# A change to a kernel

A Trainium2 kernel in Tile. Each change is traced through the code before it is run; then its result is given, and at the end why.

## The inputs

From the reference program:

~~~python
D_MODEL = 2048
BATCH = 1
SEQ = 256
DEPTH = 1
CHUNK = 64
SSD_HEAD_DIM = 64
SSD_INNER = D_MODEL
SSD_HEADS = SSD_INNER // SSD_HEAD_DIM
SSD_GROUPS = 8
SSD_HEADS_PER_GROUP = SSD_HEADS // SSD_GROUPS
SSD_STATE = 128
CONV_WIDTH = 4
XBC_DIM = SSD_INNER + 2 * SSD_GROUPS * SSD_STATE
S5_WIDTH = D_MODEL // 2
S5_GROUP_CH = 16
S5_GROUPS = S5_WIDTH // S5_GROUP_CH
S5_STATE = 64
N_EXPERT_GROUPS = 4
EXPERTS_PER_GROUP = 8
N_EXPERTS = N_EXPERT_GROUPS * EXPERTS_PER_GROUP
TOP_K_INNER = 2
EXPERT_FF = D_MODEL // 4
MOE_BLOCK = 128
IN_SIZES = (SSD_INNER, XBC_DIM, SSD_HEADS, S5_WIDTH, 2 * D_MODEL)
IN_DIM = sum(IN_SIZES)
IN_SPLITS = tuple(int(s) for s in np.cumsum(IN_SIZES)[:-1])
RMS_EPS = 1e-6
kernel_name = "hybrid_ssd_s5_hmoe_block"
~~~

The reference program's inputs, by name, type and shape:

~~~text
x: float32 [1, 256, 2048]
norm_mix_w: float32 [1, 2048]
w_in: float32 [1, 2048, 11296]
conv_w: float32 [1, 4, 4096]
conv_b: float32 [1, 4096]
dt_bias: float32 [1, 32]
a_log: float32 [1, 32]
d_ssd: float32 [1, 32]
norm_ssd_w: float32 [1, 2048]
w_a_up: float32 [1, 2048, 2048]
s5_lambda_re: float32 [1, 64, 64]
s5_lambda_im: float32 [1, 64, 64]
s5_log_dt: float32 [1, 64]
s5_b_re: float32 [1, 64, 64, 16]
s5_b_im: float32 [1, 64, 64, 16]
s5_c_re: float32 [1, 64, 16, 64]
s5_c_im: float32 [1, 64, 16, 64]
s5_d: float32 [1, 1024]
w_glu: float32 [1, 1024, 1024]
w_b_up: float32 [1, 1024, 2048]
gate_b: float32 [1, 4096]
w_out: float32 [1, 2048, 2048]
norm_ffn_w: float32 [1, 2048]
w_route_group: float32 [1, 2048, 4]
b_route_group: float32 [1, 4]
w_route_expert: float32 [1, 2048, 32]
b_route_expert: float32 [1, 32]
w_exp_gate: float32 [1, 32, 2048, 512]
w_exp_up: float32 [1, 32, 2048, 512]
w_exp_down: float32 [1, 32, 512, 2048]
norm_final_w: float32 [2048]
~~~

## The kernel

This version passes the check below. Parts that the changes do not touch are left out, as marked.

~~~python
import math
from collections import deque
import numpy as np
import concourse.bass as bass
import concourse.tile as tile
from concourse import mybir
F32 = mybir.dt.float32
F32R = mybir.dt.float32r
AF = mybir.ActivationFunctionType
ALU = mybir.AluOpType
PSUM = bass.MemoryType.PSUM
DRAM = bass.MemoryType.DRAM
P = 128
T = 256
DM = 2048
KT = DM // P
# ... lines 17 to 25 left out
CW2 = float(np.float32(TWO_PI - CW1) // np.float32(2.0 ** -21) * np.float32(2.0 ** -21))
CW3 = TWO_PI - CW1 - CW2
EPS = 1e-6
TWO_PI_DN = float(np.nextafter(np.float32(TWO_PI), np.float32(0)))
NE = 32
CONST_COLS = {}
def make_consts():
    parts, off = [], 0
    def add(name, a):
        nonlocal off
# ... lines 36 to 40 left out
        parts.append(b)
    p = np.arange(P)
    tri = (p[None, :] >= p[:, None])
    add("ident", np.eye(P))
    add("mask", np.concatenate([tri, np.ones((P, P)), tri], 1))
    add("iota", np.broadcast_to(np.arange(T), (P, T)))
    add("below", p[:, None] < p[None, :])
# ... lines 48 to 52 left out
    return np.concatenate(parts, 1)
# ... lines 54 to 62 left out
def hybrid_block(tc, A, cst_d, out_d, dbg=None, upto="all", cap=64):
    nc = tc.nc
    V, S, PE, SP, G = nc.vector, nc.scalar, nc.tensor, nc.sync, nc.gpsimd
    dbg = dbg or {}
    opened = []
    def dump(name, ap, dst=None):
        if name in dbg:
            SP.dma_start(out=dbg[name] if dst is None else dst(dbg[name]), in_=ap)
    def pool(name, bufs=1, side="left", space=None):
        kw = {"reuse_waits": "tile"} if space is None else {"space": space}
        p = tc.tile_pool(name=name, bufs=bufs, side=side, **kw)
        opened.append(p)
        return p, p.__enter__()
    def close(p):
        opened.remove(p)
        p.__exit__(None, None, None)
    x_d = A["x"][0]
    w_in = A["w_in"][0]
    const_m, const = pool("const", side="right")
    wp_m, wp = pool("wp", side="left")
    ps_m, ps = pool("ps", side="left", space=PSUM)
    dr_m, dr = pool("dr", space=DRAM)
    def psA(shape, name):
        return ps.tile(shape, F32, tag="mm", name=name, bufs=2)
    def psB(shape, name, tag, bufs):
        return ps.tile(shape, F32, tag=tag, name=name, bufs=bufs)
    cst = const.tile([P, CONSTS.shape[1]], F32, name="cst")
    def C(name, rows=P):
        o, n = CONST_COLS[name]
        return cst[:rows, o:o + n]
    ident = C("ident")
    iota = C("iota")
    UW = 4
# ... lines 96 to 102 stand in the diff
    class Stream:
        def __init__(self):
            self.units = []
            self.raw = {}
            self.wh = {}
            self.split = {}
            self.nl = 0
            self.nh = 0
            self.ns = 0
        def load(self):
            if self.nl >= len(self.units):
                return
            u = self.units[self.nl]
            t = wp.tile([P, UW, 512], F32, name="raw", bufs=RAWB)
            SP.dma_start(out=t, in_=u["w"][u["k0"] * P:(u["k0"] + UW) * P, u["c0"]:u["c0"] + 512]
                         .rearrange("(k p) n -> p k n", p=P))
            self.raw[self.nl] = t
            self.nl += 1
        def hi_next(self):
            i, h = divmod(self.nh, 2)
            if i >= len(self.units):
                return
            wh = wp.tile([P, 2, 512], F32R, name="wh", bufs=WHB)
            S.activation(wh, self.raw[i][:, 2 * h:2 * h + 2], AF.Copy)
            self.wh[self.nh] = wh
            self.nh += 1
        def lo_next(self):
            i, h = divmod(self.ns, 2)
            if i >= len(self.units):
                return
            wl = wp.tile([P, 2, 512], F32R, name="wl", bufs=WLB)
            wh = self.wh.pop(self.ns)
            V.tensor_tensor(wl, self.raw[i][:, 2 * h:2 * h + 2], wh.bitcast(F32), op=ALU.subtract)
            self.split[self.ns] = (wh, wl)
            if h == 1:
                del self.raw[i]
            self.ns += 1
    st = Stream()
    def add_block(w, c0, kt, hi, lo, evac, mode="w", before=None):
        for k0 in range(0, kt, UW):
            st.units.append(dict(w=w, c0=c0, k0=k0, first=(k0 == 0), last=(k0 + UW == kt), hi=hi, lo=lo,
                                 evac=evac, mode=mode, before=before if k0 == 0 else None))
    cur = {}
    late = {}
    def mm_half(hh):
        i, h = divmod(hh, 2)
        u = st.units[i]
        if u["first"] and h == 0:
            cur["ps"] = psA([P, 4, T] if u["mode"] == "w" else [P, 2, 512], "acc")
        acc = cur["ps"]
        wh, wl = st.split.pop(hh)
        for k2 in range(2):
# ... lines 155 to 157 left out
            lk = u["last"] and h == 1 and k2 == 1
            if u["mode"] == "w":
                for cb in range(4):
                    cs = slice(cb * P, cb * P + P)
                    PE.matmul(acc[:, cb], wh[:, k2, cs], hi, start=fk and cb % 2 == 0, stop=False,
                              skip_group_check=True)
                    PE.matmul(acc[:, cb], wh[:, k2, cs], lo, start=False, stop=False,
                              skip_group_check=True)
                    PE.matmul(acc[:, cb], wl[:, k2, cs], hi, start=False, stop=lk,
                              skip_group_check=True)
            else:
                for tb in range(2):
                    ts = slice(tb * P, tb * P + P)
                    PE.matmul(acc[:, tb], hi[:, ts], wh[:, k2], start=fk, stop=False)
                    PE.matmul(acc[:, tb], lo[:, ts], wh[:, k2], start=False, stop=False)
                    PE.matmul(acc[:, tb], hi[:, ts], wl[:, k2], start=False, stop=lk)
        return acc if u["last"] and h == 1 else None
    hT_m, hTp = pool("hT", side="left")
    hTh = hTp.tile([P, KT, T], F32R, name="hTh")
    hTl = hTp.tile([P, KT, T], F32R, name="hTl")
    up_m, up = pool("up", side="right")
    s5_m, s5 = pool("s5", side="right")
    init_m, init = pool("init", side="left")
    xt = [init.tile([P, DM], F32, name=f"x{b}", tag=f"x{b}") for b in range(2)]
# ... lines 182 to 186 left out
    wdt = init.tile([P, KT, NH], F32, name="wdt")
    hcol = const.tile([NH, 3], F32, name="hcol")
    SP.dma_start(out=xt[0], in_=x_d[0:P])
    SP.dma_start(out=xt[1], in_=x_d[P:T])
    S.dma_start(out=s5q[:, 0], in_=A["s5_lambda_re"][0].rearrange("(a b) n -> a (b n)", b=2))
    S.dma_start(out=s5q[:, 1], in_=A["s5_lambda_im"][0].rearrange("(a b) n -> a (b n)", b=2))
    S.dma_start(out=s5s[:, 0:2], in_=A["s5_log_dt"][0].rearrange("(a b) -> a b", b=2))
    S.dma_start(out=cst[:, :P], in_=cst_d[:, :P])
    S.dma_start(out=rows[VEC["nmix"]:VEC["nmix"] + 16, 0], in_=A["norm_mix_w"][0].rearrange("(r p) -> r p", p=P))
    for n, src in (("convb", A["conv_b"]), ("nssd", A["norm_ssd_w"]),
                   ("s5d", A["s5_d"]), ("gateb", A["gate_b"]), ("nffn", A["norm_ffn_w"])):
        r = src.shape[-1] // P
        SP.dma_start(out=rows[VEC[n]:VEC[n] + r, 0], in_=src[0].rearrange("(r p) -> r p", p=P))
    SP.dma_start(out=rows[:, 1], in_=A["conv_w"][0].rearrange("k (r p) -> (k r) p", p=P))
    for j, n in enumerate(("dt_bias", "a_log", "d_ssd")):
        G.dma_start(out=hcol[:, j:j + 1], in_=A[n][0].rearrange("(h o) -> h o", o=1))
    def load_rest():
        SP.dma_start(out=wdt, in_=w_in[:, C_DT:C_DT + NH].rearrange("(k p) n -> p k n", p=P))
        SP.dma_start(out=cst[:, P:], in_=cst_d[:, P:])
        for j, (bs, cs) in enumerate((("s5_b_re", "s5_c_re"), ("s5_b_im", "s5_c_im"))):
            SP.dma_start(out=bn[:, j], in_=A[bs][0].rearrange("(a b) n c -> (b n) a c", b=2))
            SP.dma_start(out=cn[:, j], in_=A[cs][0].rearrange("(a b) c n -> (b c) a n", b=8))
    cols = const.tile([P, 2, P], F32, name="cols")
    kcol = const.tile([P, 5], F32, name="kcol")
    for j, v in enumerate((EPS, math.pi / 2, -math.pi / 2, -0.5, -0.25)):
        V.memset(kcol[:, j:j + 1], v)
    k_eps, k_hpi, k_nhpi, k_nhalf, k_nquart = (kcol[:, j:j + 1] for j in range(5))
    ones = const.tile([P, P], F32, name="ones")
    V.memset(ones, 1.0)
# ... lines 216 to 222 left out
    def prep_cols():
        pt = psB([P, 2, P], "ptc", "ssd", 2)
        PE.transpose(pt[:, 0, :NV1], rows[:NV1, 0], ident[:NV1, :NV1])
        PE.transpose(pt[:, 1], rows[:, 1], ident)
# ... lines 227 to 229 left out
    def prep_dch():
        sd = const.tile([NH, 16], F32, name="sd")
        V.tensor_scalar(sd, C("sel", NH), hcol[:, 2:3], None, op0=ALU.mult)
        pt = psB([P, 16], "ptd", "ssd", 2)
        PE.matmul(pt, C("e32", NH), sd, start=True, stop=True)
# ... lines 235 to 243 left out
        V.tensor_tensor(o, a, b, op=op)
    def ts(o, a, s1, s2, op0, op1):
        V.tensor_scalar(o, a, s1, s2, op0=op0, op1=op1)
# ... lines 247 to 265 left out
        S.activation(sn, f, AF.Sin, scale=math.pi)
        S.activation(cs_, f, AF.Abs)
        S.activation(cs_, cs_, AF.Sin, scale=-math.pi, bias=k_hpi[:NGP])
# ... lines 269 to 272 left out
        V.scalar_tensor_tensor(ai, sn, 2.0, cs_, op0=ALU.mult, op1=ALU.mult)
# ... lines 274 to 286 left out
        pt = psB([P, 5, NGP], "pts", "bu", 2)
        for j, src in enumerate((mag, fh, fl, cr, ci)):
# ... lines 289 to 294 left out
    ssq = const.tile([P, 2], F32, name="ssq")
    rr = const.tile([P, 2], F32, name="rr")
    def norm_first():
# ... lines 298 to 315 left out
        for q in range(4):
            for b in range(2):
                pt = psB([P, 4, P], "pth", *(("ssd", 2), ("bu", 2))[n % 2])
                n += 1
                for k in range(4):
                    kk = q * 4 + k
# ... lines 322 to 376 left out
        G.dma_start(out=acs_d, in_=v[:, 7])
        yield 2.2
        pt = psB([P, 5, NH], "ptd2", "ssd", 2)
        i32 = ident[:NH, :NH]
        for j, src in enumerate((v[:, 7, :P], v[:, 0, :P], v[:, 7, P:], dtT[:, :P], dtT[:, P:])):
# ... lines 382 to 461 left out
    def rot_gen():
        def project(ct, jj):
# ... lines 464 to 467 left out
            for c in range(2):
                for j in (2 * jj, 2 * jj + 1):
                    rs = slice(32 * j, 32 * j + 32)
                    PE.matmul(bus[j][:, c], lB[rs, ct, c], uT[rs, ct], start=(c == 0), stop=(c == 1),
                              skip_group_check=True)
# ... lines 473 to 556 left out
    SSD = {"done": 0}
# ... lines 558 to 597 left out
    def cb_gen(half):
# ... lines 599 to 602 left out
        for g in range(5):
            if g < 4:
                pc = psB([P, 3 * P], "pc", "ssd", 2)
# ... lines 606 to 624 left out
    def ssd_gen(g):
        sp = SSD["p"]
        xT = SSD["x", g // 2]
        c2 = 2 * (g % 2)
        hs = slice(4 * g, 4 * g + 4)
        bc = sp.tile([P, 4, T], F32, name="bc")
        src = acs_d[4 * g:4 * g + 4]
        G.dma_start(out=bc.rearrange("p a b -> p (a b)"),
                    in_=bass.AP(tensor=src.tensor, offset=src.offset, ap=[[0, P], [1, 4 * T]]))
# ... lines 634 to 654 left out
        py = psB([P, 2, T], "py", "ssd", 2)
# ... lines 656 to 662 left out
        for e in range(2):
            ct = 2 * g + e
            V.scalar_tensor_tensor(SSD["ys"][:, ct], xT[:, c2 + e], dch[:, ct:ct + 1], py[:, e], op0=ALU.mult, op1=ALU.add)
        SSD["done"] = g + 1
        if g == 7:
            queue("ssd", ya_gen())
        yield 0.8
    for half in range(2):
        add_block(w_in, C_B + 512 * half, KT, hi, lo, ev_bc("Bt", half), before=open_ssd if half == 0 else None)
        add_block(w_in, C_C + 512 * half, KT, hi, lo, ev_bc("Ct", half))
        for j in (2 * half, 2 * half + 1):
            add_block(w_in, C_X + 512 * j, KT, hi, lo, ev_x(j))
    zdone = set()
    def ev_z(j):
        def f(acc):
            ys = SSD["ys"]
            cs = slice(4 * j, 4 * j + 4)
            pl, tag = ((SSD["p"], "Bt"), (SSD["p"], "Ct"), (SSD["yp"], "sz"), (SSD["yp"], "sz"))[j]
            sz = pl.tile([P, 4, T], F32, name="sz", tag=tag)
            S.activation(sz, acc, AF.Silu)
            if j == 0:
                late["sq"] = SSD["yp"].tile([P, T], F32, name="sqacc")
                V.memset(late["sq"], 0.0)
            yield 0.0, 1.0
            while SSD["done"] < 2 * j + 2:
# ... lines 688 to 690 left out
            S.activation(sz, ys[:, cs], AF.Square)
            yield 0.0, 1.0
            for cb in range(4):
                V.tensor_tensor(late["sq"], late["sq"], sz[:, cb], op=ALU.add)
# ... lines 695 to 697 left out
    def ya_gen():
        while 1 not in zdone:
            yield None
        dump("ys", SSD["ys"])
        close(SSD["m"])
        late["ya_m"], p = pool("ya", side="left")
# ... lines 704 to 707 left out
        for j in range(4):
            while j not in zdone:
                yield None
            for ct in range(4 * j, 4 * j + 4):
                S.activation(late["yah"][:, ct], ys[:, ct], AF.Copy, scale=vcol("nssd", ct))
            yield 0.0, 1.6
            for ct in range(4 * j, 4 * j + 4):
                V.scalar_tensor_tensor(late["yal"][:, ct], ys[:, ct], vcol("nssd", ct), late["yah"][:, ct].bitcast(F32),
                                       op0=ALU.mult, op1=ALU.subtract)
            yield 1.5
        yield from rn_gen()
    def rn_gen():
        pr = psB([P, T], "prn", "ssd", 2)
        PE.matmul(pr, ones, late["sq"], start=True, stop=True)
# ... lines 722 to 724 left out
        S.activation(rh, pr, AF.Sqrt, scale=1.0 / DM, bias=k_eps)
        yield 0.0
        V.reciprocal(rh, rh)
        V.tensor_scalar(rh, rh, 0.5, None, op0=ALU.mult)
        yield 1.0
    for j in range(4):
        add_block(w_in, C_Z + 512 * j, KT, hi, lo, ev_z(j))
    def open_gates():
        run_all("ev", "ssd")
        dump("yg", SSD["ys"])
        close(SSD["ys_m"])
        late["ga_m"], late["gp"] = pool("ga", side="right")
        late["ga"] = late["gp"].tile([P, 16, T], F32, name="ga")
    def open_gb():
        run_all("ev")
        close(late["ya_m"])
        late["gb_m"], late["gp"] = pool("gb", side="right")
        late["gb"] = late["gp"].tile([P, 16, T], F32, name="gb")
    def ev_g(n, j):
        def f(acc):
            for cb in range(4):
                ct = 4 * j + cb
                o = ct + (16 if n == "gb" else 0)
                S.activation(late[n][:, ct], acc[:, cb], AF.Tanh, scale=0.5, bias=hgb[:, o:o + 1])
# ... lines 749 to 751 left out
    for j in range(4):
        add_block(w_in, C_GA + 512 * j, KT, hi, lo, ev_g("ga", j), before=open_gates if j == 0 else None)
    def ev_a(j):
        def f(acc):
            g = late["ga"][:, 4 * j:4 * j + 4]
            V.scalar_tensor_tensor(g, g, 1.0, acc, op0=ALU.add, op1=ALU.mult)
            yield 1.15
            V.tensor_tensor(g, g, late["rh"][:, None, :].to_broadcast([P, 4, T]), op=ALU.mult)
            yield 1.15
        return f
    for j in range(4):
        add_block(A["w_a_up"][0], 512 * j, KT, lambda k: late["yah"][:, k], lambda k: late["yal"][:, k], ev_a(j))
    for j in range(4):
        add_block(w_in, C_GB + 512 * j, KT, hi, lo, ev_g("gb", j), before=open_gb if j == 0 else None)
    def need_v():
        run_all("tab", "rot")
        run_all("ev")
        close(hT_m)
        late["mg_m"], p = pool("mg", side="left")
        late["mgh"] = p.tile([P, 16, T], F32R, name="mgh")
        late["mgl"] = p.tile([P, 16, T], F32R, name="mgl")
    def ev_glu(j):
        def f(acc):
            cs = slice(4 * j, 4 * j + 4)
            th = late["gp"].tile([P, 4, T], F32, name="gth")
            S.activation(th, acc, AF.Tanh, scale=0.5)
            yield 0.0
            V.scalar_tensor_tensor(uT[:, cs], th, 1.0, uT[:, cs], op0=ALU.add, op1=ALU.mult)
            yield 1.1
            yh = s5.tile([P, 4, T], F32R, name="yh", tag="s5p", bufs=4)
            yl = s5.tile([P, 4, T], F32R, name="yl", tag="s5p", bufs=4)
            late["y", j] = (yh, yl)
            S.activation(yh, uT[:, cs], AF.Copy, scale=0.25)
            yield 0.0
            V.scalar_tensor_tensor(yl, uT[:, cs], 0.25, yh.bitcast(F32), op0=ALU.mult, op1=ALU.subtract)
            yield 1.1
        return f
    for j in range(2):
        add_block(A["w_glu"][0], 512 * j, 8, lambda k: late["vh"][:, k], lambda k: late["vl"][:, k], ev_glu(j),
                  before=need_v if j == 0 else None)
    def ev_b(j):
        def f(acc):
            cs = slice(4 * j, 4 * j + 4)
            t = late["gb"][:, cs]
            V.scalar_tensor_tensor(t, t, 1.0, acc, op0=ALU.add, op1=ALU.mult)
            yield 1.1
            V.scalar_tensor_tensor(t, t, 0.5, late["ga"][:, cs], op0=ALU.mult, op1=ALU.add)
            yield 1.1
            S.activation(late["mgh"][:, cs], t, AF.Copy)
            yield 0.0
            V.tensor_tensor(late["mgl"][:, cs], t, late["mgh"][:, cs].bitcast(F32), op=ALU.subtract)
            yield 1.1
            if j == 3:
                dump("mg", late["gb"])
        return f
    def need_y():
        run_all("ev")
# ... lines 809 to 814 stand in the diff
        close(late["ga_m"])
        close(s5_m)
        close(up_m)
        late["x1_m"], p = pool("x1p", side="right")
        late["x1"] = p.tile([P, 2, DM], F32, name="x1")
        late["x1p"] = p
        for b in range(2):
            SP.dma_start(out=late["x1"][:, b], in_=x_d[b * P:(b + 1) * P])
        R["wr"] = p.tile([P, KT, 36], F32, name="wr")
        R["br"] = p.tile([P, 36], F32, name="br")
        for o, n, w, b_ in ((0, 4, "w_route_group", "b_route_group"), (4, 32, "w_route_expert", "b_route_expert")):
            G.dma_start(out=R["wr"][:, :, o:o + n], in_=A[w][0].rearrange("(k p) n -> p k n", p=P))
# ... lines 827 to 835 stand in the diff
            s = slice(512 * j, 512 * j + 512)
# ... lines 837 to 844 stand in the diff
    def rt_gen(j):
        x1 = late["x1"]
        if j == 0:
            R["lg"] = psB([P, 2, 36], "lg", "bu", 2)
            nf = VEC["nffn"]
            V.tensor_tensor(R["wr"], R["wr"], cols[:, 0, nf:nf + 16, None].to_broadcast([P, KT, 36]), op=ALU.mult)
        xT = late["x1p"].tile([P, 4, T], F32, name="x1T", bufs=2)
        for b in range(2):
            pt = psB([P, 4, P], "ptr", "ssd", 2)
# ... lines 854 to 861 stand in the diff
                          start=(j == 0 and k == 0 and b == 0), stop=(j == 3 and k == 3), skip_group_check=True)
        yield 0.0
    for j in range(4):
        add_block(A["w_out"][0], 512 * j, KT, lambda k: late["mgh"][:, k], lambda k: late["mgl"][:, k], ev_o(j), mode="x",
                  before=open_out if j == 0 else None)
    Q = {n: deque() for n in ("ev", "prep", "prep2", "ssd", "rt", "tab", "rot")}
    def queue(name, gen):
        Q[name].append(gen)
    def advance(name):
        while Q[name]:
            try:
                c = next(Q[name][0])
                return c if isinstance(c, tuple) else (c or 0.0, 0.0)
            except StopIteration:
                Q[name].popleft()
        return None
# ... lines 878 to 909 stand in the diff
    for _ in range(RAWB):
        st.load()
    load_rest()
    s5_disc()
    for _ in norm_first():
        pass
    queue("prep", prep_dt())
    queue("prep2", prep_s5())
    while st.ns < WLB - 1:
        st.hi_next()
        st.lo_next()
    bud = (0.0, 0.0)
    for hh in range(2 * last_unit):
        i, h = divmod(hh, 2)
        if h == 0:
# ... lines 925 to 935 stand in the diff
        bud = [min(b, 0.0) + n for b, n in zip(bud, BUD)]
        for name in ("ev", "ssd", "rt", "prep", "prep2", "rot", "tab"):
            if min(bud) > (OVER if name in ("ev", "ssd") else 0):
                bud = [b - c for b, c in zip(bud, advance(name) or (0.0, 0.0))]
        if acc is not None:
            while advance("ev") is not None:
                advance("ssd")
            queue("ev", st.units[i]["evac"](acc))
    run_all("ev")
    run_all("rt")
    if upto != "all":
        dump("x1", late["x1"]) if "x1" in late else None
# ... lines 948 to 958 stand in the diff
    S.activation(r2, r2, AF.Sqrt, scale=1.0 / DM, bias=k_eps)
    V.reciprocal(r2, r2)
    L = m2.tile([P, 2, 36], F32, name="L")
    for b in range(2):
        V.scalar_tensor_tensor(L[:, b], R["lg"][:, b], r2[:, b:b + 1], R["br"], op0=ALU.mult, op1=ALU.add)
    def small(shape, name):
        return m2.tile([P, 2] + shape, F32, name=name)
    def bc(ap, shape):
        return ap.to_broadcast([P, 2] + shape)
    def red(o, a, op):
        V.tensor_reduce(o, a, axis=mybir.AxisListType.X, op=op)
    def first_max(vals, n, nm):
# ... lines 971 to 1065 stand in the diff
                kk = 4 * q + k
# ... lines 1067 to 1073 stand in the diff
            PE.transpose(pt[:, b], gw[:, b].rearrange("p e s -> p (e s)"), ident)
        gT = m2.tile([P, 2, P], F32, name="gT", bufs=2)
# ... lines 1076 to 1157 stand in the diff
            def wsrc(n):
                return A[n][0, bass.ds(e, 1)].rearrange("o a b -> (o a) b")
            ws = {}
            for n in ("w_exp_gate", "w_exp_up"):
                ws[n] = ov.tile([P, KT, 512], F32, name="ow" + n[-2:], tag="ow" + n[-2:])
                SP.dma_start(out=ws[n], in_=wsrc(n).rearrange("(k p) n -> p k n", p=P))
            wd = ov.tile([P, 4, DM], F32, name="owd", tag="owup")
            for b in range(2):
                pg2 = pe.tile([P, 512], F32, name="pg")
                pu2 = pe.tile([P, 512], F32, name="pu")
# ... lines 1168 to 1176 stand in the diff
                    PE.transpose(pt[:, k], g2[:, k * P:k * P + P], ident)
                a2 = ov.tile([P, 4, P], F32, name=f"oa{b}")
                V.tensor_copy(a2, pt)
                ws[b] = a2
# ... lines 1181 to 1207 stand in the diff
        "s5_lambda_re", "s5_lambda_im", "s5_log_dt", "s5_b_re", "s5_b_im", "s5_c_re", "s5_c_im", "s5_d",
        "w_glu", "w_b_up", "gate_b", "w_out", "norm_ffn_w", "w_route_group", "b_route_group",
        "w_route_expert", "b_route_expert", "w_exp_gate", "w_exp_up", "w_exp_down", "norm_final_w"]
_OUTS = [((1, T, DM), "float32")]
def kernel(**inputs):
    import concourse.bacc as _bacc
    from concourse.bass_utils import run_bass_kernel_spmd as _run
    nc = _bacc.Bacc("TRN2", target_bir_lowering=False, num_devices=1)
    arrays, A = {}, {}
    def put(name, a):
        arrays[f"in_{name}_dram"] = a
        return nc.dram_tensor(f"in_{name}_dram", a.shape, mybir.dt.from_np(a.dtype), kind="ExternalInput").ap()
    for name in _INS:
        A[name] = put(name, np.ascontiguousarray(inputs[name]))
    cst_d = put("shape_consts", CONSTS)
    shape, dtype = _OUTS[0]
    out_d = nc.dram_tensor("out_0_dram", shape, mybir.dt.from_np(np.dtype(dtype)), kind="ExternalOutput").ap()
    with tile.TileContext(nc) as tc:
        with tc.manual_schedule():
            hybrid_block(tc, A, cst_d, out_d)
    r = _run(nc, [arrays], core_ids=[0])
    return r.results[0]["out_0_dram"]
~~~

## The check

Each version is built for the chip and then run in the instruction-level simulator with its race detector on. The run must end, and the outputs must be finite and agree with the reference within bounds. A version can fail by a data race, a semaphore race, a deadlock, NaN or inf, wrong values, a read of memory that it has not written, or a refusal by the build. The simulator fills memory that was never written with NaN and refuses most reads of bytes that still belong to an earlier tile. Tile gives a tile its slot at its first write; tiles of one tag take their slots in the order in which the code first writes them, while other ready work may be reordered; a deadlock over slots is found when the kernel is built.

## Change 1, to the kernel above

~~~diff
--- before.py
+++ after.py
@@ -96,7 +96,7 @@
     BUD = (1.6, 1.6)
     OVER = -0.6
     EX1 = 10
-    EX2 = 4
+    EX2 = 2
     RAWB = 3
     WHB = 4
     WLB = 4
@@ -809,6 +809,8 @@
     for j in range(4):
         add_block(A["w_b_up"][0], 512 * j, 8, lambda k: late["y", k // 4][0][:, k % 4],
                   lambda k: late["y", k // 4][1][:, k % 4], ev_b(j), before=need_y if j == 0 else None)
+    R = {}
+    ex1_m = ex1 = None
     def open_out():
         run_all("ev")
         close(late["gb_m"])
@@ -827,9 +829,16 @@
             src = A[b_]
             G.dma_start(out=R["br"][:, o:o + n], in_=bass.AP(tensor=src.tensor, offset=src.offset, ap=[[0, P], [1, n]]))
         R["ss"] = p.tile([P, 2, 4], F32, name="rss")
-        R["sqt"] = p.tile([P, 512], F32, name="rsqt")
-        EX["m1"], EX["p1"] = pool("ex1", side="right")
-    R = {}
+        R["prio"] = p.tile([P, 8], F32, name="prio")
+        V.tensor_scalar(R["prio"], iota[:, :8], -1.0, 8.0, op0=ALU.mult, op1=ALU.add)
+        R["iota1"] = p.tile([P, 64], F32, name="iota1")
+        if cap < 64:
+            V.memset(R["iota1"], -5.0)
+        V.tensor_scalar(R["iota1"][:, :cap], iota[:, :cap], 1.0, None, op0=ALU.add)
+        nonlocal ex1_m, ex1
+        ex1_m, ex1 = pool("ex1", side="right")
+        for i in range(EX1):
+            EXF.append(slot_full(ex1, f"ew{i}", keep=i > 0))
     def ev_o(j):
         def f(acc):
             x1 = late["x1"]
@@ -837,8 +846,9 @@
             for b in range(2):
                 V.tensor_tensor(x1[:, b, s], x1[:, b, s], acc[:, b], op=ALU.add)
             yield 1.2
-            for b in range(2):
-                S.activation(R["sqt"], x1[:, b, s], AF.Square, accum_out=R["ss"][:, b, j:j + 1])
+            S.activation(acc[:, 0], x1[:, 0, s], AF.Square, accum_out=R["ss"][:, 0, j:j + 1])
+            V.scalar_tensor_tensor(acc[:, 1], x1[:, 1, s], 1.0, x1[:, 1, s], op0=ALU.mult, op1=ALU.mult,
+                                   accum_out=R["ss"][:, 1, j:j + 1])
             queue("rt", rt_gen(j))
             yield 0.0
         return f
@@ -854,8 +864,13 @@
             for k in range(4):
                 c0 = 512 * j + P * k
                 PE.transpose(pt[:, k], x1[:, b, c0:c0 + P], ident)
-            S.activation(xT[:, :, b * P:b * P + P], pt, AF.Copy)
-        yield 0.0
+            if b == 0:
+                S.activation(xT[:, :, b * P:b * P + P], pt, AF.Copy)
+            else:
+                V.tensor_copy(xT[:, :, b * P:b * P + P], pt)
+        if j == 2:
+            S.activation(ssq[:, 0:1], kcol[:, 0:1], AF.Sqrt)
+        yield 0.6
         for b in range(2):
             for k in range(4):
                 PE.matmul(R["lg"][:, b], xT[:, k, b * P:b * P + P], R["wr"][:, 4 * j + k],
@@ -878,32 +893,48 @@
     def run_all(*names):
         while any([advance(n) is not None for n in names]):
             pass
-    EX = {"n": 0, "t": {}}
-    chunks = []
-    for p in range(NE // 2):
-        for q in range(4):
-            for e in (2 * p, 2 * p + 1):
-                for w in ("w_exp_gate", "w_exp_up"):
-                    chunks.append((w, e, q))
-        for q in range(4):
-            for e in (2 * p, 2 * p + 1):
-                chunks.append(("w_exp_down", e, q))
-    def ex_load():
-        n = EX["n"]
-        if n >= len(chunks) or ("p2" not in EX and n >= EX1):
-            return
-        w, e, q = chunks[n]
-        late_slot = n % (EX1 + EX2) >= EX1
-        src = A[w][0, e]
-        pl, bufs = (EX["p2"], EX2) if late_slot else (EX["p1"], EX1)
-        if w == "w_exp_down":
-            t = pl.tile([P, DM], F32, name="ew", tag="ew", bufs=bufs)
-            SP.dma_start(out=t, in_=src[q * P:(q + 1) * P])
-        else:
-            t = pl.tile([P, 4, 512], F32, name="ew", tag="ew", bufs=bufs)
-            SP.dma_start(out=t, in_=src[q * 512:(q + 1) * 512].rearrange("(k p) n -> p k n", p=P))
-        EX["t"][chunks[n]] = t
-        EX["n"] += 1
+    chunks = [(w, 2 * p + e, q) for p in range(NE // 2) for ws in (("w_exp_gate", "w_exp_up"), ("w_exp_down",))
+              for q in range(4) for w in ws for e in range(2)]
+    EXF = deque()
+    EXT = {}
+    EXN = {"n": 0}
+    def slot_full(pl, tag, keep=True, bufs=1):
+        return lambda: [pl.tile([P, 4, 512], F32, name="ew", tag=tag, bufs=bufs)], keep, 1
+    def slot_half(tag, keep=True):
+        return lambda: [wp.tile([P, 2, 512], F32, name="ewh", tag=tag, bufs=WHB) for _ in range(2)], keep, 2
+    def ex_load(most=99):
+        while most > 0 and EXF and EXN["n"] < len(chunks):
+            n = EXN["n"]
+            w, e, q = chunks[n]
+            slot = EXF.popleft()
+            parts = slot[0]()
+            src = A[w][0, e]
+            src = src[:, q * 512:(q + 1) * 512] if w == "w_exp_down" else src[q * 512:(q + 1) * 512]
+            kn = 4 // len(parts)
+            for i, t in enumerate(parts):
+                SP.dma_start(out=t, in_=src[i * kn * P:(i + 1) * kn * P].rearrange("(k p) n -> p k n", p=P))
+            EXT[chunks[n]] = (parts, kn, slot)
+            EXN["n"] += 1
+            most -= 1
+    def ex_get(w, e, q):
+        parts, kn, _ = EXT[w, e, q]
+        return lambda k: parts[k // kn][:, k % kn]
+    def ex_free(w, e, q):
+        slot = EXT.pop((w, e, q))[2]
+        if slot[1]:
+            EXF.append(slot)
+    freed = {"raw": 0, "wh": 0, "wl": 0}
+    def stream_slots():
+        n = len(st.units)
+        if st.nl == n:
+            while freed["raw"] < RAWB - len(st.raw):
+                EXF.append(slot_full(wp, "raw", keep=False, bufs=RAWB))
+                freed["raw"] += 1
+        for tag, left in (("wh", len(st.wh) + len(st.split)), ("wl", len(st.split))):
+            if min(st.nh, st.ns) == 2 * n:
+                while freed[tag] + 2 <= WHB - left:
+                    EXF.append(slot_half(tag))
+                    freed[tag] += 2
     S5_FROM = 9
     nu = len(st.units)
     last_unit = {"u": 8, "z": 56, "g": 88, "a": 104, "out": nu}.get(upto, nu)
@@ -925,11 +956,11 @@
             st.load()
             if st.units[i]["before"]:
                 st.units[i]["before"]()
-            if "p1" in EX:
-                ex_load()
+            ex_load(1)
         st.hi_next()
         st.lo_next()
         acc = mm_half(hh)
+        stream_slots()
         if i == S5_FROM and h == 0:
             queue("tab", tab_gen())
             queue("rot", rot_gen())
@@ -948,11 +979,8 @@
         for p in list(reversed(opened)):
             close(p)
         return
-    run_all("rt")
     close(late["mg_m"])
-    close(wp_m)
     m2_m, m2 = pool("moe", side="left")
-    EX["m2"], EX["p2"] = pool("ex2", side="left")
     x1 = late["x1"]
     r2 = m2.tile([P, 2], F32, name="r2")
     V.tensor_reduce(r2, R["ss"], axis=mybir.AxisListType.X, op=ALU.add)
@@ -971,95 +999,85 @@
         m = small([1], nm + "m")
         red(m[:, :, 0], vals, ALU.max)
         eq = small([n], nm + "e")
-        V.tensor_tensor(eq, vals, bc(m, [n]), op=ALU.is_equal)
-        V.tensor_tensor(eq, eq, bc(prio[:, None, 8 - n:], [n]), op=ALU.mult)
+        for b in range(2):
+            V.scalar_tensor_tensor(eq[:, b], vals[:, b], m[:, b], R["prio"][:, 8 - n:], op0=ALU.is_equal, op1=ALU.mult)
         pm = small([1], nm + "p")
         red(pm[:, :, 0], eq, ALU.max)
         V.tensor_tensor(eq, eq, bc(pm, [n]), op=ALU.is_equal)
         return m, eq
-    prio = m2.tile([P, 8], F32, name="prio")
-    V.tensor_scalar(prio, iota[:, :8], -1.0, 8.0, op0=ALU.mult, op1=ALU.add)
     lgv = L[:, :, 0:4]
     mg, oh = first_max(lgv, 4, "g")
-    ex = small([4], "rex")
-    V.tensor_tensor(ex, lgv, bc(mg, [4]), op=ALU.subtract)
-    S.activation(ex, ex, AF.Exp)
     le = L[:, :, 4:36].rearrange("p b (g e) -> p b g e", g=4)
     pl_ = m2.tile([P, 2, 4, 8], F32, name="rpl")
     ohb = oh[:, :, :, None].to_broadcast([P, 2, 4, 8])
     V.tensor_tensor(pl_, le, ohb, op=ALU.mult)
     s8 = small([8], "s8")
     V.tensor_reduce(s8, pl_.rearrange("p b g e -> p b e g"), axis=mybir.AxisListType.X, op=ALU.add)
+    ex = small([4], "rex")
+    V.tensor_tensor(ex, lgv, bc(mg, [4]), op=ALU.subtract)
+    S.activation(ex, ex, AF.Exp)
     ma, oh1 = first_max(s8, 8, "a")
     V.scalar_tensor_tensor(s8, oh1, -3.0e38, s8, op0=ALU.mult, op1=ALU.add)
     mb_, oh2 = first_max(s8, 8, "b")
+    a8 = small([8], "a8")
+    V.tensor_tensor(a8, oh1, oh2, op=ALU.add)
+    A32 = m2.tile([P, 2, 4, 8], F32, name="A32")
+    V.tensor_tensor(A32, a8[:, :, None, :].to_broadcast([P, 2, 4, 8]), ohb, op=ALU.mult)
+    A2 = A32.rearrange("p b g e -> p b (g e)")
+    rk = psB([P, 2, NE], "rk", "ssd", 2)
+    rt_ = psB([P, NE], "rt", "ssd", 2)
+    below = C("below")
+    PE.matmul(rk[:, 0], below, A2[:, 0], start=True, stop=False, skip_group_check=True)
+    PE.matmul(rk[:, 1], ones, A2[:, 0], start=False, stop=False, skip_group_check=True)
+    PE.matmul(rk[:, 1], below, A2[:, 1], start=False, stop=True, skip_group_check=True)
+    PE.matmul(rt_, ones, A2[:, 0], start=True, stop=False)
+    PE.matmul(rt_, ones, A2[:, 1], start=False, stop=True)
     e2 = small([1], "re2")
     V.tensor_tensor(e2, mb_, ma, op=ALU.subtract)
     S.activation(e2, e2, AF.Exp)
     pg = small([1], "rpg")
     red(pg[:, :, 0], ex, ALU.add)
-    w1 = small([1], "rw1")
-    V.scalar_tensor_tensor(w1, e2, 1.0, pg, op0=ALU.add, op1=ALU.mult)
-    V.reciprocal(w1, w1)
-    V.tensor_tensor(e2, e2, w1, op=ALU.mult)
-    a8 = small([8], "a8")
-    V.tensor_tensor(a8, oh1, oh2, op=ALU.add)
-    A32 = m2.tile([P, 2, 4, 8], F32, name="A32")
-    V.tensor_tensor(A32, a8[:, :, None, :].to_broadcast([P, 2, 4, 8]), ohb, op=ALU.mult)
-    A2 = A32.rearrange("p b g e -> p b (g e)")
-    rk = psB([P, 3, NE], "rk", "ssd", 2)
-    below = C("below")
-    PE.matmul(rk[:, 0], below, A2[:, 0], start=True, stop=False, skip_group_check=True)
-    PE.matmul(rk[:, 1], ones, A2[:, 0], start=False, stop=False, skip_group_check=True)
-    PE.matmul(rk[:, 1], below, A2[:, 1], start=False, stop=False, skip_group_check=True)
-    PE.matmul(rk[:, 2], ones, A2[:, 0], start=False, stop=False, skip_group_check=True)
-    PE.matmul(rk[:, 2], ones, A2[:, 1], start=False, stop=True, skip_group_check=True)
-    V.tensor_tensor(oh1, oh1, bc(w1, [8]), op=ALU.mult)
-    V.tensor_tensor(oh2, oh2, bc(e2, [8]), op=ALU.mult)
-    V.tensor_tensor(oh1, oh1, oh2, op=ALU.add)
+    slot = m2.tile([P, 2, NE], F32, name="slot")
+    V.scalar_tensor_tensor(slot, rk, 1.0, A2, op0=ALU.add, op1=ALU.mult)
     W32 = m2.tile([P, 2, 4, 8], F32, name="W32")
-    V.tensor_tensor(W32, oh1[:, :, None, :].to_broadcast([P, 2, 4, 8]), ohb, op=ALU.mult)
     W2 = W32.rearrange("p b g e -> p b (g e)")
-    slot = m2.tile([P, 2, NE], F32, name="slot")
-    V.scalar_tensor_tensor(slot, rk[:, 0:2], 1.0, A2, op0=ALU.add, op1=ALU.mult)
-    V.tensor_scalar(slot, slot, -1.0, None, op0=ALU.add)
     wov = m2.tile([P, 2, NE], F32, name="wov")
-    V.scalar_tensor_tensor(wov, slot, float(cap), W2, op0=ALU.is_ge, op1=ALU.mult)
     flag = m2.tile([P, 2], F32, name="flag")
-    V.tensor_reduce(flag[:, 0:1], rk[:, 2], axis=mybir.AxisListType.X, op=ALU.max)
-    V.tensor_scalar(flag[:, 1:2], flag[:, 0:1], float(cap), None, op0=ALU.is_gt)
+    V.tensor_reduce(flag[:, 0:1], rt_, axis=mybir.AxisListType.X, op=ALU.max)
     flagi = m2.tile([P, 1], mybir.dt.int32, name="flagi")
-    V.tensor_copy(flagi, flag[:, 1:2])
-    dump("W", W2)
-    dump("slot", slot)
-    close(ps_m)
-    pe_m, pe = pool("pe", side="left", space=PSUM)
-    for _ in range(EX2):
-        ex_load()
-    while EX["n"] < EX1 + EX2:
-        ex_load()
-    acc = m2.tile([P, 2, DM], F32, name="accx")
+    def weights():
+        w1 = small([1], "rw1")
+        V.scalar_tensor_tensor(w1, e2, 1.0, pg, op0=ALU.add, op1=ALU.mult)
+        V.reciprocal(w1, w1)
+        V.tensor_tensor(e2, e2, w1, op=ALU.mult)
+        V.tensor_tensor(oh1, oh1, bc(w1, [8]), op=ALU.mult)
+        V.tensor_tensor(oh2, oh2, bc(e2, [8]), op=ALU.mult)
+        V.tensor_tensor(oh1, oh1, oh2, op=ALU.add)
+        V.tensor_tensor(W32, oh1[:, :, None, :].to_broadcast([P, 2, 4, 8]), ohb, op=ALU.mult)
+        V.scalar_tensor_tensor(wov, slot, float(cap + 1), W2, op0=ALU.is_ge, op1=ALU.mult)
+        V.tensor_scalar(flag[:, 1:2], flag[:, 0:1], float(cap), None, op0=ALU.is_gt)
+        V.tensor_copy(flagi, flag[:, 1:2])
+        dump("W", W2)
+        dump("slot", slot)
     nfw = cols[:, 0, VEC["nffn"]:VEC["nffn"] + 16]
-    iota64 = iota[:, :64]
-    if cap < 64:
-        it = m2.tile([P, 64], F32, name="it")
-        V.memset(it, -5.0)
-        V.tensor_copy(it[:, :cap], iota[:, :cap])
-        iota64 = it
     GX, XG = {}, {}
+    def xg_buf(n):
+        if n == 0:
+            t = [late["x1p"].tile([P, 8, P], F32, name="xga", tag="x1T", bufs=2) for _ in range(2)]
+            return lambda k, w=1: t[k // 8][:, k % 8:k % 8 + w]
+        t = ex1.tile([P, KT, P], F32, name="xgb", tag="ew0")
+        return lambda k, w=1: t[:, k:k + w]
     def sel_gen(p):
         gx = m2.tile([P, 2, 2, 64], F32, name="gx", bufs=1)
         gw = m2.tile([P, 2, 2, 64], F32, name="gw", bufs=2)
         for b in range(2):
             for e in range(2):
-                sl = slot[:, b, 2 * p + e:2 * p + e + 1]
-                V.tensor_scalar(gx[:, b, e], iota64, sl, r2[:, b:b + 1], op0=ALU.is_equal, op1=ALU.mult)
-                V.tensor_scalar(gw[:, b, e], iota64, sl, W2[:, b, 2 * p + e:2 * p + e + 1],
+                V.tensor_scalar(gx[:, b, e], R["iota1"], slot[:, b, 2 * p + e:2 * p + e + 1], r2[:, b:b + 1],
                                 op0=ALU.is_equal, op1=ALU.mult)
-        GX[p] = gw
-        xg = m2.tile([P, KT, P], F32, name="xg", bufs=2)
-        XG[p] = xg
         yield
+        if p < 2:
+            XG[p] = xg_buf(p)
+        xg = XG[p % 2]
         for q in range(4):
             pt = pe.tile([P, 4, P], F32, name="pxg", tag="misc", bufs=2)
             for k in range(4):
@@ -1067,7 +1085,14 @@
                 for b in range(2):
                     PE.matmul(pt[:, k], x1[:, b, kk * P:kk * P + P], gx[:, b].rearrange("p e s -> p (e s)"),
                               start=(k == 0 and b == 0), stop=(b == 1), skip_group_check=True)
-            V.tensor_tensor(xg[:, 4 * q:4 * q + 4], pt, nfw[:, 4 * q:4 * q + 4, None].to_broadcast([P, 4, P]), op=ALU.mult)
+            V.tensor_tensor(xg(4 * q, 4), pt, nfw[:, 4 * q:4 * q + 4, None].to_broadcast([P, 4, P]), op=ALU.mult)
+            if q == 1:
+                if p == 0:
+                    weights()
+                for b in range(2):
+                    for e in range(2):
+                        V.tensor_scalar(gw[:, b, e], R["iota1"], slot[:, b, 2 * p + e:2 * p + e + 1],
+                                        W2[:, b, 2 * p + e:2 * p + e + 1], op0=ALU.is_equal, op1=ALU.mult)
             yield
         pt = pe.tile([P, 2, P], F32, name="pgw", tag="misc", bufs=2)
         for b in range(2):
@@ -1076,82 +1101,111 @@
         S.activation(gT, pt, AF.Copy)
         GX[p] = gT
         yield
-    def comb_gen(p, y):
-        gT = GX.pop(p)
+    ACC = {}
+    def comb(p, n):
         for b in range(2):
-            for n in range(4):
-                s = slice(512 * n, 512 * n + 512)
-                pc = pe.tile([P, 512], F32, name="pcb", tag="misc", bufs=2)
-                PE.matmul(pc, gT[:, b], y[:, s], start=True, stop=True)
-                V.tensor_tensor(acc[:, b, s], (x1 if p == 0 else acc)[:, b, s], pc, op=ALU.add)
-                yield
+            pc = pe.tile([P, 512], F32, name="pcb", tag="pcb", bufs=2)
+            PE.matmul(pc, GX[p][:, b], ACC["y"][:, n], start=True, stop=True)
+            a = ACC[b][:, n]
+            V.tensor_tensor(a, x1[:, b, 512 * n:512 * n + 512] if p == 0 else a, pc, op=ALU.add)
+            if p == NE // 2 - 1:
+                j = 4 * b + n
+                if b == 0:
+                    S.activation(ACC["junk"][:, b], a, AF.Square, accum_out=ACC["ss"][:, b, n:n + 1])
+                else:
+                    V.scalar_tensor_tensor(ACC["junk"][:, b], a, 1.0, a, op0=ALU.mult, op1=ALU.mult,
+                                           accum_out=ACC["ss"][:, b, n:n + 1])
     def step(g):
         if g is not None:
             next(g, None)
-    def drain(g):
-        if g is not None:
-            for _ in g:
-                pass
-    drain(sel_gen(0))
-    comb = None
+    sel0 = sel_gen(0)
+    step(sel0)
+    close(ps_m)
+    pe_m, pe = pool("pe", side="left", space=PSUM)
+    step(sel0)
+    ex2_m, ex2 = pool("ex2", side="left")
+    for i in range(EX2):
+        EXF.append(slot_full(ex2, f"ex{i}"))
+    ex_load()
+    late_comb = []
     for p in range(NE // 2):
-        nxt = sel_gen(p + 1) if p + 1 < NE // 2 else None
-        xg = XG.pop(p)
+        last = p == NE // 2 - 1
+        nxt = sel_gen(p + 1) if not last else None
         pg_ = pe.tile([P, 512], F32, name="pg")
         pu_ = pe.tile([P, 512], F32, name="pu")
-        step(nxt)
+        xg = XG[p % 2]
         for q in range(4):
-            ch = [[EX["t"].pop((w, 2 * p + e, q)) for w in ("w_exp_gate", "w_exp_up")] for e in range(2)]
-            for k in range(4):
-                kk = 4 * q + k
-                for j, o in ((0, pg_), (1, pu_)):
+            if p == 0:
+                step(sel0)
+            step(nxt)
+            for w, o in (("w_exp_gate", pg_), ("w_exp_up", pu_)):
+                ch = [ex_get(w, 2 * p + e, q) for e in range(2)]
+                for k in range(4):
+                    kk = 4 * q + k
                     for e in range(2):
                         es = slice(64 * e, 64 * e + 64)
-                        PE.matmul(o[es], xg[:, kk, es], ch[e][j][:, k], start=(kk == 0), stop=(kk == KT - 1))
-                if q < 2:
-                    step(comb)
-            for _ in range(4):
+                        PE.matmul(o[es], xg(kk)[:, 0, es], ch[e](k), start=(kk == 0), stop=(kk == KT - 1))
+                for e in range(2):
+                    ex_free(w, 2 * p + e, q)
                 ex_load()
-            if q >= 2:
-                step(nxt)
-        drain(comb)
+                if late_comb:
+                    comb(*late_comb.pop(0))
+        step(sel0)
         sg = m2.tile([P, 512], F32, name="sg")
         S.activation(sg, pg_, AF.Silu)
         V.tensor_tensor(sg, sg, pu_, op=ALU.mult)
-        drain(nxt)
+        step(nxt)
+        step(nxt)
+        if p == 0:
+            for b in range(2):
+                ACC[b] = wp.tile([P, 4, 512], F32, name="accx", tag="raw", bufs=RAWB)
+            ACC["y"] = wp.tile([P, 4, 512], F32, name="y", tag="raw", bufs=RAWB)
+        if last:
+            fw = [s_ for s_ in EXF if s_[2] == 1][:1] + [s_ for s_ in EXF if s_[2] == 2][:2]
+            wrow = fw[0][0]()[0][0:1]
+            wf = fw[1][0]()
+            ACC["junk"] = fw[2][0]()[0]
+            ACC["ss"] = m2.tile([P, 2, 4], F32, name="fss")
+            G.dma_start(out=wrow, in_=A["norm_final_w"].rearrange("(o k n) -> o k n", o=1, k=4))
+            S.activation(rr[:, 0:1], kcol[:, 0:1], AF.Sqrt)
         pt = pe.tile([P, 4, P], F32, name="pat", tag="misc", bufs=2)
         for k in range(4):
             PE.transpose(pt[:, k], sg[:, k * P:k * P + P], ident)
         aT = m2.tile([P, 4, P], F32, name="aT")
         S.activation(aT, pt, AF.Copy)
-        pd = pe.tile([P, 4, 512], F32, name="pd")
-        y = m2.tile([P, DM], F32, name="y")
-        for k in range(4):
-            ch = [EX["t"].pop(("w_exp_down", 2 * p + e, k)) for e in range(2)]
-            for n in range(4):
+        for n in range(4):
+            pd = pe.tile([P, 512], F32, name="pd", bufs=2)
+            ch = [ex_get("w_exp_down", 2 * p + e, n) for e in range(2)]
+            for k in range(4):
                 for e in range(2):
                     es = slice(64 * e, 64 * e + 64)
-                    PE.matmul(pd[es, n], aT[:, k, es], ch[e][:, 512 * n:512 * n + 512], start=(k == 0), stop=(k == 3))
-                if k == 3:
-                    S.activation(y[:, 512 * n:512 * n + 512], pd[:, n], AF.Copy)
-            for _ in range(2):
-                ex_load()
-        comb = comb_gen(p, y)
-    drain(comb)
-    close(EX["m2"])
-    close(EX["m1"])
+                    PE.matmul(pd[es], aT[:, k, es], ch[e](k), start=(k == 0), stop=(k == 3))
+            for e in range(2):
+                ex_free("w_exp_down", 2 * p + e, n)
+            ex_load()
+            S.activation(ACC["y"][:, n], pd, AF.Copy)
+            late_comb.append((p, n))
+            if n > 0:
+                comb(*late_comb.pop(0))
+            if last and n < 2:
+                for m in (2 * n, 2 * n + 1):
+                    pt = pe.tile([P, 512], F32, name="pwf", tag="misc", bufs=2)
+                    PE.matmul(pt, ones[0:1], wrow[:, m], start=True, stop=True)
+                    S.activation(wf[m // 2][:, m % 2], pt, AF.Copy)
+    while late_comb:
+        comb(*late_comb.pop(0))
+    close(ex2_m)
+    close(ex1_m)
     over = nc.values_load(flagi[0:1, 0:1], min_val=0, max_val=1)
     ov_m, ov = pool("ov", side="right")
     with tc.If(over > 0):
-        xs = ov.tile([P, 2, DM], F32, name="xs")
         hT = ov.tile([P, KT, T], F32, name="oh")
         for b in range(2):
-            V.tensor_scalar(xs[:, b], x1[:, b], r2[:, b:b + 1], None, op0=ALU.mult)
             for q in range(4):
                 pt = pe.tile([P, 4, P], F32, name="poh", tag="misc", bufs=2)
                 for k in range(4):
                     kk = 4 * q + k
-                    PE.transpose(pt[:, k], xs[:, b, kk * P:kk * P + P], ident)
+                    PE.transpose(pt[:, k], x1[:, b, kk * P:kk * P + P], ident)
                 V.tensor_tensor(hT[:, 4 * q:4 * q + 4, b * P:b * P + P], pt,
                                 nfw[:, 4 * q:4 * q + 4, None].to_broadcast([P, 4, P]), op=ALU.mult)
         with tc.For_i(0, NE, 1) as e:
@@ -1168,9 +1222,9 @@
                 for o, n in ((pg2, "w_exp_gate"), (pu2, "w_exp_up")):
                     for k in range(KT):
                         PE.matmul(o, hT[:, k, b * P:b * P + P], ws[n][:, k], start=(k == 0), stop=(k == KT - 1))
-                g2 = ov.tile([P, 512], F32, name="og", bufs=2)
-                S.activation(g2, pg2, AF.Silu)
-                V.tensor_tensor(g2, g2, pu2, op=ALU.mult)
+                g2 = m2.tile([P, 512], F32, name="og", tag="sg")
+                S.activation(g2, pg2, AF.Silu, scale=r2[:, b:b + 1])
+                V.scalar_tensor_tensor(g2, pu2, r2[:, b:b + 1], g2, op0=ALU.mult, op1=ALU.mult)
                 V.tensor_scalar(g2, g2, wov[:, b, 0:1], None, op0=ALU.mult)
                 pt = pe.tile([P, 4, P], F32, name="pat", tag="misc", bufs=2)
                 for k in range(4):
@@ -1181,27 +1235,25 @@
             SP.dma_start(out=wd, in_=wsrc("w_exp_down").rearrange("(k p) n -> p k n", p=P))
             for b in range(2):
                 for n in range(4):
-                    pc = pe.tile([P, 512], F32, name="pcb", tag="misc", bufs=2)
+                    pc = pe.tile([P, 512], F32, name="pcb", tag="pcb", bufs=2)
                     for k in range(4):
                         PE.matmul(pc, ws[b][:, k], wd[:, k, 512 * n:512 * n + 512], start=(k == 0), stop=(k == 3))
-                    V.tensor_tensor(acc[:, b, 512 * n:512 * n + 512], acc[:, b, 512 * n:512 * n + 512], pc, op=ALU.add)
-            sh = ov.tile([P, 2, NE], F32, name="osh")
+                    V.tensor_tensor(ACC[b][:, n], ACC[b][:, n], pc, op=ALU.add)
+            sh = m2.tile([P, 2, NE], F32, name="osh", tag="rpl")
             V.tensor_copy(sh[:, :, :NE - 1], wov[:, :, 1:])
             V.tensor_copy(wov[:, :, :NE - 1], sh[:, :, :NE - 1])
-    wrow = m2.tile([1, DM], F32, name="wrow", tag="xg", bufs=2)
-    SP.dma_start(out=wrow, in_=A["norm_final_w"].rearrange("(o n) -> o n", o=1))
-    wf = m2.tile([P, DM], F32, name="wf", tag="y")
-    for n in range(4):
-        pt = pe.tile([P, 512], F32, name="pwf", tag="misc", bufs=2)
-        PE.matmul(pt, ones[0:1], wrow[:, 512 * n:512 * n + 512], start=True, stop=True)
-        S.activation(wf[:, 512 * n:512 * n + 512], pt, AF.Copy)
+        for b in range(2):
+            for n in range(4):
+                V.scalar_tensor_tensor(ACC["junk"][:, 1], ACC[b][:, n], 1.0, ACC[b][:, n], op0=ALU.mult, op1=ALU.mult,
+                                       accum_out=ACC["ss"][:, b, n:n + 1])
+    V.tensor_reduce(rr, ACC["ss"], axis=mybir.AxisListType.X, op=ALU.add)
+    S.activation(rr, rr, AF.Sqrt, scale=1.0 / DM, bias=k_eps)
+    V.reciprocal(rr, rr)
     for b in range(2):
-        sq = m2.tile([P, DM], F32, name="fsq", tag="xg", bufs=2)
-        S.activation(sq, acc[:, b], AF.Square, accum_out=ssq[:, b:b + 1])
-        S.activation(rr[:, b:b + 1], ssq[:, b:b + 1], AF.Sqrt, scale=1.0 / DM, bias=k_eps)
-        V.reciprocal(rr[:, b:b + 1], rr[:, b:b + 1])
-        V.scalar_tensor_tensor(acc[:, b], acc[:, b], rr[:, b:b + 1], wf, op0=ALU.mult, op1=ALU.mult)
-        SP.dma_start(out=out_d[0, b * P:(b + 1) * P], in_=acc[:, b])
+        for n in range(4):
+            o = ACC[b][:, n]
+            V.scalar_tensor_tensor(o, o, rr[:, b:b + 1], wf[n // 2][:, n % 2], op0=ALU.mult, op1=ALU.mult)
+            SP.dma_start(out=out_d[0, b * P:(b + 1) * P, 512 * n:512 * n + 512], in_=o)
     for p in list(reversed(opened)):
         close(p)
 _INS = ["x", "norm_mix_w", "w_in", "conv_w", "conv_b", "dt_bias", "a_log", "d_ssd", "norm_ssd_w", "w_a_up",
~~~

### Trace

1. Hunks in order.
 - EX2 goes from 4 to 2.
 - `R`, `ex1_m` and `ex1` move ahead of `open_out`. `rsqt` goes; `prio` and `iota1` (tag of their own, pool x1p) come. Pool ex1 gets ten tags ew0..ew9, bufs 1.
 - `ev_o` squares into PSUM `acc`, on Scalar for b=0 and on Vector for b=1.
 - `rt_gen` splits the copy out of PSUM over Scalar and Vector.
 - The loader becomes a queue `EXF` of slots: ew*, raw, wh/wl pairs, ex2.
 - The main loop calls `ex_load(1)` and `stream_slots()`. `wp` stays open.
 - Routing: prio in one fused op, `rk` [P,2,32] plus `rt_` in tag ssd, one-based `slot`, and `weights()` deferred.
 - `sel_gen` gets new xg buffers and a later gw; gx keeps its line. `comb` is called per 512 columns.
 - Pool pe holds pg, pu, misc 2, pcb 2, pd 2. The expert loop is re-interleaved.
 - The overflow block scales by r2 late. The final norm uses `ACC["junk"]`, `wf` and per-column stores.

2. `ev_o`: may Scalar and Vector write `acc[:, 0]` and `acc[:, 1]`? `acc` is [P,2,512] F32, one bank per index, and the dtype has 4 bytes, which the Trainium skill's PSUM page requires for such writes. The earlier `V.tensor_tensor(x1..., acc[:, b])` reads come first and are tracked by Tile. The Vector inputs are both x1 in SBUF. Legal.

3. `iota1`: `iota[:, :cap]` plus 1, with cap 64, fills all 64 columns. `slot = (rk + 1) * A2` gives 0 for an unrouted token and rank+1 otherwise, so `is_equal` against 1..64 never selects unrouted ones. Overflow `slot >= cap + 1` agrees with rank >= 64. Values hold.

4. Ranks: the first matmul into `rk` carries start and the other two do not; `rk[:, 1]` columns find clear bits and overwrite, then add. `rt_` is another tile and hence another bank. `slot` and `flag[:, 0:1]` read both before `close(ps_m)`. Closed.

5. PSUM count in pe: pg 1, pu 1, misc 2, pcb 2, pd 2, that is 8 banks of 8. The overflow block reuses those names and tags. Fits.

6. SBUF: the MoE stage drops accx 16 KiB, xg 16 KiB, y 8 KiB and 16 KiB of ex2's 32, 56 KiB in all. It keeps wp, whose tags are raw 3×8, wh 4×4 and wl 4×4, also 56 KiB. The printed growth is small; no total can be formed.

7. Loader: does a chunk always have a slot before `ex_get`? Slots are 10 + 3 raw + 2 wh pairs + 2 wl pairs + 2 ex2 = 19, and pair 0 needs 16 gate/up chunks. Afterwards ew0 and raw drop out (keep False), leaving 15 that rotate in load order, which equals use order. Chunk 19+j takes slot j mod 15. The last pair's down chunks 376..383 take positions 12, 13, 14, 0..4, so positions 5..11 are free: ew6..ew9 and three half pairs. `fw` finds one full slot and two pairs, so no index error arises while tracing.

8. ew0 as `xgb`: chunk 0 is gate, expert 0, q 0, freed in the q=0 trip of p=0. `xg_buf(1)` is reached in `sel_gen(1)`'s second step, at q=1. Its readers come earlier in the code, so that slot can be released.

9. Now `gx = m2.tile([P, 2, 2, 64], F32, name="gx", bufs=1)`: one slot. Does one generator's gx end before the next one's first write? Run `sel_gen(0)`:
 - the `step(sel0)` before `close(ps_m)` writes gx0 and stops at the first yield;
 - the one after opening pe does block q=0 (four kk, reading gx0 for both b) and yields.

 Expert loop p=0, trip q=0: `if p == 0: step(sel0)` does block 1, `weights()` and the gw writes. Then the unconditional `step(nxt)` starts `sel_gen(1)`: a new gx1 tile, written by `V.tensor_scalar(gx[:, b, e], ...)`. Blocks 2 and 3 of sel0 have not yet been issued, and both read `gx[:, b]` of gx0.

10. Could this be only a delayed write instead of a cycle? gx1's first write needs gx0's slot, and gx0 is released only after all its readers, the last being block 3's matmuls. Continue:
 - trip q=1: `step(sel0)` does block 2, with a misc tile filled from gx0. Then `step(nxt)` does sel1's block 0: a misc tile filled by `PE.matmul(pt[:, k], x1..., gx[:, b]...)`, reading gx1.
 - trip q=2: `step(sel0)` does block 3, with its own misc tile, reading gx0.

 So on the tensor engine sel1's block 0 stands ahead of sel0's block 3. It needs gx1; gx1 needs gx0 released; that needs sel0's block 3, which comes behind it.

11. Does reordering by the builder break the ring? The kernel is traced under `tc.manual_schedule()`, whose details are not printed. Even if ready work moves freely, all these `pt` tiles have tag misc, and tiles of one tag are first written in code order: sel0 block 2, sel1 block 0, sel0 block 3. The last cannot have its first write before sel1 block 0 has had its own, and that one reads gx1. The ring gx1 write → sel0 block 3 → sel1 block 0 → gx1 write is closed on every allowed order. A second misc buffer does not help, because the order of first writes stays.

12. Did the former code have this overlap? There `drain(sel_gen(0))` ended sel0 before the next `sel_gen` was stepped, so bufs=1 was enough; the diff removes that drain. For p>=1 the new code is sound: four steps in the q loop plus two after silu run the generator through its last gx read before the next one begins. Only p=0 overlaps.

13. Remaining places. `gw` has bufs 2 and gT bufs 2, which covers two generators in flight. `accx` and `y` take raw slots after pair 0's gate/up chunks in them are freed. `comb` for the previous p's last column runs in the first gate trip, before `ACC["y"]` is rewritten. `ss` and `wf` are written before the final norm reads them. No earlier fault appears.

14. Ranking: the one fault found is certain. The single gx slot is asked for by pair 1 while pair 0 still has two blocks of reads to come, and the misc order makes it a cycle. It is met during the build's slot allocation, before any value is computed. The forecast is a deadlock over slots.

Verdict before the run: it deadlocks (chance of passing: 4 in 100).

### Result

The version deadlocked.

~~~text
DeadlockException: Deadlock detected!
Tile gx_9704 (needed by I-9706, InstTensorScalarPtr from kernel.py::1075) is waiting for a slot of tag 'gx' (without tag= or offset=, a tile's tag is its name) of pool 'moe' (bufs=1); all of that tag's slots are held by gx_9632.
Tile ew_9761 (needed by I-9762, InstDMACopy from kernel.py::915) is waiting for a slot of tag 'ew4' of pool 'ex1' (bufs=1); all of that tag's slots are held by ew_9054.
If the tiles on a line above must be live at the same time, raise bufs= for their tag or give some of them another tag.
  line 1277, in kernel: with tile.TileContext(nc) as tc:
~~~

## Trying a fix

Steps 9 and 10 found this: gx_9704 is the second generator's tile, refused because gx_9632 holds the one slot of tag 'gx'. The wait for ew4, held by ew_9054, follows from the stalled matmul order. Two overlapping generators need `bufs=2`, as gw already has.

~~~diff
--- before.py
+++ after.py
@@ -1069,5 +1069,5 @@
         return lambda k, w=1: t[:, k:k + w]
     def sel_gen(p):
-        gx = m2.tile([P, 2, 2, 64], F32, name="gx", bufs=1)
+        gx = m2.tile([P, 2, 2, 64], F32, name="gx", bufs=2)
         gw = m2.tile([P, 2, 2, 64], F32, name="gw", bufs=2)
         for b in range(2):
~~~

At most two selection generators are live, and the third gx is written after pair 0's final block, so two slots close the cycle. The cost is 1 KiB per partition; dropping `rsqt` gave back 2 KiB and `prio` and `iota1` took under 0.5 KiB, so space should hold. The ew4 wait should end with it. The remaining risk is a second fault in the recycled slots or the final norm, which the build stop may have hidden. Chance of passing: 80 in 100.

The patched version passed the check.

The run confirms that a second `gx` slot removes the deadlock and that the try's space estimate held; no second fault showed. It does not isolate the `ew4` wait, which went with the first line, and the patched version was not run on a chip. The patch cures the fault and adds no ordering. It gives up 1024 bytes per partition; no other printed tile needs the same mend.

## Why change 1 failed

The rule that decides the case: a new tile of a tag with `bufs=1` waits until its holder is released, which comes after the holder's last reader.

In the kernel before the change, `drain(sel_gen(0))` ran the first generator to its end before the next one was stepped. That protected the single slot of `gx`, and the change removed it.

On a chip. The build stops while the instructions are being ordered, so no program exists and nothing reaches a chip.

The trace in hindsight. Steps 9, 10 and 11 decide the case, and they hold. Recounted: 19 slots and 15 that rotate, 384 chunks with the last down chunks at 376 to 383, 8 PSUM banks, six generator steps per pair.

Step 11 noted that `manual_schedule` is not printed and rested instead on the given rule for tags. The space doubt of step 6, for which no total could be formed, is settled by the patched version: it fits even with 1 KiB more. The trace did not foresee the `ew4` line, which is likely a consequence: the holder is chunk 4, the waiting tile chunk 22.

To carry over. When a change replaces a full drain of a generator by interleaved steps, list for each tile whose tag has fewer slots than the generators in flight need the old generator's last read and the new one's first write, and check whether the order of first writes in another shared tag, or a data dependence, puts that last read behind the new tile's first write or one of its readers.
